# A change to a kernel

A Trainium2 kernel in raw Bass. Each change is traced through the code before it is run; then its result is given, and at the end why.

## The inputs

From the reference program:

~~~python
D_MODEL = 1024
BATCH = 1
SEQ = 1024
DEPTH = 1
MEM_LEN = 256
EXPAND = 2
D_MIX = EXPAND * D_MODEL
GLA_HEADS = 4
GLA_HEAD_K = 128
GLA_HEAD_V = 256
GLA_KEY_WIDTH = GLA_HEADS * GLA_HEAD_K
GLA_VAL_WIDTH = GLA_HEADS * GLA_HEAD_V
GLA_LOWRANK = 16
GLA_GATE_TAU = 16.0
HGRN_HEADS = 4
HGRN_HEAD_DIM = 128
HGRN_WIDTH = HGRN_HEADS * HGRN_HEAD_DIM
LB_FLOOR = 1e-30
XATTN_HEADS = 4
XATTN_HEAD_DIM = 128
XATTN_WIDTH = XATTN_HEADS * XATTN_HEAD_DIM
SPLIT_SIZES = (GLA_KEY_WIDTH, GLA_KEY_WIDTH, GLA_VAL_WIDTH, GLA_LOWRANK,
               HGRN_WIDTH, HGRN_WIDTH, HGRN_WIDTH,
               XATTN_WIDTH,
               D_MIX)
D_IN_PROJ = 6160
CHUNK = 16
NORM_EPS = 1e-6
GRID_W = 64
CTX_LEN = 256
N_MIXERS = 2
N_CONV_LAYERS = (DEPTH + N_MIXERS - 1) // N_MIXERS
N_DELTA_LAYERS = DEPTH // N_MIXERS
CONV_WIDTH = 31
DN_HEADS = 8
DN_HEAD_DIM = D_MODEL // DN_HEADS
DN_SHORT_CONV = 5
DN_CHUNK = 64
N_DIRS = 2
DN_QKV = 3 * D_MODEL
FFN_HIDDEN = 4 * D_MODEL
EPS = 1e-6
def setup_inputs(seed=0):
    out = dict(first_inputs(seed))
    for name, value in second_inputs(seed + 1).items():
        if name != "x":
            out[name + "_2"] = value
    return out
def setup_inputs(seed=0):
    import zlib
    import numpy as np
    out = dict(_drawn_inputs(seed))
    spreads = {}
    factors = {'gla_b_gate': 3.319,
     'norm1_g_2': 8.0,
     'norm2_g_2': 17.492,
     'final_g_2': 19.491,
     'conv_b_pw1_2': 8.0,
     'conv_b_dw_2': 8.0,
     'conv_ln_g_2': 23.051,
     'conv_ln_b_2': 23.63,
     'conv_b_pw2_2': 40.894}
    for name, (base, spread) in spreads.items():
        noise = np.random.default_rng([zlib.crc32(name.encode()), seed]).standard_normal(out[name].shape)
        drawn = base * np.exp(spread * noise) if base else spread * noise
        out[name] = __import__('jax').numpy.asarray(drawn.astype(out[name].dtype))
    for name, factor in factors.items():
        out[name] = (out[name] * factor).astype(out[name].dtype)
    return out
~~~

## The kernel

This version passes the check below. Parts that the changes do not touch are left out, as marked.

~~~python
from contextlib import ExitStack
import numpy as np
import concourse.bass as bass
from concourse import mybir
F32 = mybir.dt.float32
F32R = mybir.dt.float32r
U8 = mybir.dt.uint8
ALU = mybir.AluOpType
ACT = mybir.ActivationFunctionType
AXX = mybir.AxisListType.X
T = 1024
D = 1024
NT = T // 128
KT = D // 128
EPS = 1e-6
SCALE = 128.0 ** -0.5
FLOOR = 1e-30
SEG = 64
NSEG = T // SEG
TAPS = 31
PAD = TAPS // 2
SEGP = SEG + 2 * PAD
NG = 4
GT = 4
HG = 8
NW = 4
# ... lines 27 to 33 stand in the diff
        ("w_dw", 8 * TAPS), ("b_dw", 8), ("ln_g", 8), ("ln_b", 8), ("b_pw2", 8)]
VOFF, _o = {}, 0
for _n, _c in VECS:
    VOFF[_n] = _o
# ... lines 38 to 78 left out
class Queue:
    def __init__(self, sem):
        self.sem, self.ops = sem, []
    def __call__(self, fn, *waits):
        ws = list(flat(waits))
# ... lines 84 to 89 left out
    def dma(self, chan, fn, *waits):
        ws = list(flat(waits))
# ... lines 92 to 96 left out
        self.ops.append((op, chan.sem))
        return Dma(chan.sem, chan.count)
    def number(self):
        n = 0
        for op, sem in self.ops:
            if sem is None and op.needed:
                n += 1
            op.count = n
    def emit(self, eng):
        seen = {}
        for op, dsem in self.ops:
# ... lines 108 to 113 left out
            if dsem is not None:
# ... lines 115 to 122 left out
        self.items, self.n, self.free = items, 0, [None] * len(items)
    def take(self):
        i = self.n % len(self.items)
        self.n += 1
        return i, self.items[i], self.free[i]
def build_program(nc, wall, wmod, xT, memT, vecs, gup, ident_d, masks_d, out, oscr):
    es = ExitStack()
    with es:
# ... lines 131 to 133 left out
        def at(name, cols, dt, off):
            assert off + cols * size[dt] <= END, (name, off + cols * size[dt] - END)
            return nc.alloc_sbuf_tensor_at(name, [128, cols], dt, offset=off)
        def take(name, cols, dt=F32):
            o = base[0]
            base[0] += (cols * size[dt] + 31) // 32 * 32
            return at(name, cols, dt, o)
        hb0 = base[0]
# ... lines 142 to 146 left out
        ident = take("ident", 128)
        ones = take("ones", 128)
        masks = take("masks", 7 * 256, U8)
        vec = take("vec", NV)
        small = take("small", 176)
# ... lines 152 to 155 left out
        K4 = 4096
        BANKS = [es.enter_context(nc.psum_tensor(f"B{i}", [128, 512], F32))[:, :] for i in range(8)]
        def sem(name):
            return es.enter_context(nc.semaphore(name))
        PE, AC, DV, PO, SP = (Queue(sem(f"s_{n}")) for n in ("pe", "act", "dve", "pool", "sp"))
        G, S, O = Ring(BANKS[0:3]), Ring(BANKS[3:6]), Ring(BANKS[6:8])
        def chan(name):
            return Chan(sem(name))
        def vcol(name, i=0):
            o = VOFF[name] + i
            return vec[:, o:o + 1]
# ... lines 167 to 169 left out
        def copy(o, i, *w, scale=None):
            if scale is None:
                return AC(lambda e: e.activation(o, i, ACT.Copy), *w)
            return AC(lambda e: e.activation(o, i, ACT.Copy, scale=scale), *w)
        def act(o, i, f, *w, **kw):
            return AC(lambda e: e.activation(o, i, f, **kw), *w)
        def tt(o, a, b, op, *w, q=None):
            return (q or DV)(lambda e: e.tensor_tensor(o, a, b, op), *w)
        def ts(o, a, s1, s2, op0, op1, *w, q=None):
            if s2 is None:
                return (q or DV)(lambda e: e.tensor_scalar(o, a, s1, None, op0), *w)
            return (q or DV)(lambda e: e.tensor_scalar(o, a, s1, s2, op0, op1), *w)
        def stt(o, a, s, b, op0, op1, *w):
            return DV(lambda e: e.scalar_tensor_tensor(out=o, in0=a, scalar=s, in1=b, op0=op0, op1=op1), *w)
        def mm(o, l, r, st, sp, *w, skip=False):
            return PE(lambda e: e.matmul(o, l, r, start=st, stop=sp, skip_group_check=skip), *w)
# ... lines 186 to 190 left out
        mhalf = small[:, 0:8]
        t_mh = PO(lambda e: e.memset(mhalf, -0.5))
        raw_ch = [chan(f"d_raw{i}") for i in range(NW)]
        n_units = len(UNITS)
        load_tok, split_tok, done_tok = {}, {}, {}
        hi_by = [AC]
        at_unit = [0]
        def u_split():
            q = len(split_tok)
            while len(load_tok) <= q:
                u_load()
            s = slice(q % NW * 1024, q % NW * 1024 + 1024)
            raw, hi, lo = RAW[:, s], WH[:, s], WL[:, s]
            if hi_by[0] is AC:
                th = copy(hi, raw, load_tok[q], done_tok.get(q - NW))
            else:
                th = ts(hi, raw, 1.0, 0.0, ALU.mult, ALU.add, load_tok[q], done_tok.get(q - NW), q=PO)
            tl = tt(lo, raw, hi.bitcast(F32), ALU.subtract, load_tok[q], th, q=PO)
            split_tok[q] = (hi, lo, th, tl)
            now["pool"] += 2.3
# ... lines 211 to 228 left out
        bg, bg2 = [], []
        credit = [0.0]
        rate = [0.5]
        turn = [0]
        def tick(us):
            credit[0] += rate[0] * us
            while credit[0] >= 1.0 and (bg or bg2):
                credit[0] -= 1.0
                step()
            if not (bg or bg2):
                credit[0] = min(credit[0], 1.0)
            now["pe"] += us
            for lane in lanes:
                while lanes[lane] and now[lane] < now["pe"] + AHEAD:
# ... lines 243 to 256 stand in the diff
        def step():
            turn[0] += 1
            lane = bg2 if (bg2 and turn[0] % 2) or not bg else bg
            step_in(lane)
        def step_in(lane):
            try:
                next(lane[0])
            except StopIteration:
                lane.pop(0)
        def drain(upto=0):
            while len(bg) > upto:
                step()
            while bg2 and not upto:
                step_in(bg2)
        PASS = 0.2133
        def gemm(outs, w, wt, rhs, rt, nk):
            hi, lo, th, tl = w
# ... lines 274 to 283 left out
        hbt = {}
        def hb(part, k, h=None):
            o = part * 8 * T + k * T
            return HB[:, o:o + T] if h is None else HB[:, o + h * 512:o + h * 512 + 512]
        def hb_tok(part, k, h):
# ... lines 289 to 298 left out
        def project(kind, evac, before=None):
# ... lines 300 to 314 left out
        def cut(x, h):
            return x[:, h * 512:(h + 1) * 512]
# ... lines 317 to 326 left out
        def by_halves(units, rhs, rt, nk, evac, between=None, outer=False):
            got = [u_get(*kind) for kind, _ in units]
            for h in range(2):
                if outer:
                    bs = [B.take() for _ in got]
                    toks = gemm_units([w for j, *w in got], [(h, bank, free) for i, bank, free in bs], unit_k, rhs, rt, nk)
                    for (j, *w), (kind, tiles), (i, bank, free), tok in zip(got, units, bs, toks):
                        B.free[i] = evac(tiles[0][0], h, bank, tok)
                        if h:
                            u_done(j, tok)
                else:
                    for (j, *w), (kind, tiles) in zip(got, units):
                        for f, wt in tiles:
                            i, bank, free = B.take()
                            tok = gemm([(h, bank, free)], w, wt, rhs, rt, nk)[h]
                            B.free[i] = evac(f, h, bank, tok)
                        if h:
                            u_done(j, tok)
                if h == 0 and between:
                    between()
            return tok
        def sums(acc, tacc, tiles=range(NT), into=None, first=True, last=True):
            i, bank, free = into or S.take()
            for t in tiles:
                tok = mm(bank[:, t:t + 1], acc[:, t * 128:(t + 1) * 128], ones[:, 0:1],
                         first and (into is None or t == tiles[0]), last, tacc, t_ones, free, skip=True)
            return i, bank[:, tiles[0]:tiles[-1] + 1], tok
# ... lines 354 to 357 left out
        def spread(r, tr_, dg, take, *w):
            n = r.shape[1]
            td = tt(dg.rearrange("p (c n) -> p c n", c=n), ident[:, :].unsqueeze(1).to_broadcast([128, n, 128]),
                    r.unsqueeze(2).to_broadcast([128, n, 128]), ALU.mult, tr_, t_ident, *w)
            i, ps, free = take()
            for h in range(n // 4):
                tok = mm(ps[:, h * 512:h * 512 + 512], ones[:, :], dg[:, h * 512:h * 512 + 512], True, True,
                         td, t_ones, free)
            return i, ps, tok
# ... lines 367 to 394 left out
        sqf, ta = [None] * 4, [None, None]
# ... lines 396 to 488 left out
        S = Ring(BANKS[3:5])
        rate[0] = 0.8
        j0, *w0 = u_get("glr")
        j1, *w1 = u_get("gq", 0)
        got = [G.take(), G.take(), G.take(), O.take()]
# ... lines 494 to 514 left out
        G.free[2], O.free[0], O.free[1] = tq0[0], tq0[1], tk0[0]
        S_free = S.free
        S = Ring(BANKS[3:6])
        S.free = S_free + [tk0[1]]
# ... lines 519 to 710 left out
        def values(name, i, vslot):
            ja, *wa = u_get(name, i, 0)
            jb, *wb = u_get(name, i, 1)
            vb = VB[vslot]
            for hf in range(4):
                gi, ps, free = G.take()
                for tl_ in range(2):
                    t = 2 * hf + tl_
                    for k in range(8):
                        hi, lo, th, tl = wa if k < 4 else wb
                        for n, (a, b, tb) in enumerate(((0, hi, th), (1, hi, th), (0, lo, tl))):
                            tok = mm(ps[:, tl_ * 256:(tl_ + 1) * 256], hb(a, k)[:, t * 128:(t + 1) * 128],
                                     b[:, (k % 4) * 256:(k % 4 + 1) * 256], k == 0 and n == 0, k == 7 and n == 2,
                                     tb, hbt[k, 0][a], free)
                        tick(3 * PASS / 2)
                if hf == 3:
                    u_done(ja, tok)
                    u_done(jb, tok)
                for tl_ in range(2):
                    t = 2 * hf + tl_
                    tv = copy(vb[:, t * 256:(t + 1) * 256], ps[:, tl_ * 256:(tl_ + 1) * 256], tok, v_free[vslot], t_R,
                              scale=xr_r[:, t:t + 1])
                G.free[gi] = tv
            return tv
# ... lines 735 to 772 left out
        rate[0] = RATE[0]
        nset = 0
        for h in range(4):
# ... lines 776 to 790 left out
            else:
                project(("gq", h), keep(tqs, q_out), lambda: drain(1))
# ... lines 793 to 816 left out
        ex, pr, om, fl = (lbw[:, 4 * i:4 * i + 4] for i in range(4))
        t1 = tt(ex, lb_, lb_, ALU.subtract, t_vec)
        t1 = act(ex, ex, ACT.Exp, t1)
        t2 = DV(lambda e: e.reciprocal(pr, ex), t1)
        t2 = tt(pr, pr, ex, ALU.mult, t2)
        t2 = tt(ex, pr, pr, ALU.subtract, t2)
        t_fl = ts(fl, ex, FLOOR, None, ALU.max, None, t2)
        t_om = ts(om, ex, -1.0, 1.0, ALU.mult, ALU.add, t2)
        rate[0] = RATE[1]
        for pr_ in range(2):
            got = []
            for i in range(2):
# ... lines 829 to 838 left out
                project(("hq", h), h_out(q, tqs), lambda: drain(1 if i == 0 else 0))
# ... lines 840 to 855 left out
        rate[0] = RATE[2]
        for h in range(4):
# ... lines 858 to 863 left out
            project(("xq", h), xq_out, lambda: drain(1))
# ... lines 865 to 869 left out
        xo = x0 + K4
# ... lines 871 to 875 left out
        MACC = [at(f"MACC{i}", 512, F32, xo + 14 * K4 + i * 2048) for i in range(2)]
        MRAW = at("MODRAW", 1536, F32, xo + 14 * K4 + 4096)
        ga_free, oi_free = [p2_done] * 2, [p2_done] * 2
        mx_free = [p2_done] * 2 + [None] * 3
        oi_ch = [chan("d_oi0"), chan("d_oi1")]
        mx_tok = {}
        def after_cross():
            drain()
# ... lines 884 to 913 left out
        modcol = modv[:, 0:48]
        t_mod = {}
# ... lines 916 to 920 left out
        def mod_load(n):
            if n < 96:
                dst = MRAW[:, n % 3 * 512:n % 3 * 512 + 512]
                mod_tok[n] = SP.dma(mod_ch[n % 3], lambda e: e.dma_start(dst, wmod[n, :, :]), mod_free[n % 3])
        def mod_sum(last=1):
# ... lines 926 to 935 left out
            cs = slice(c * 4, c * 4 + 4)
            S.free[si] = t_mod[c] = tt(modcol[:, cs], bank[:, 0:4], vcols("b_mod", 48)[:, cs], ALU.add, tp)
            mod_st["acc"][c % 2] = tp
        def mods(count):
            mod_sum()
            for n in range(mod_st["n"], min(96, mod_st["n"] + count)):
                c, k = n // 8, n % 8
                src = MRAW[:, n % 3 * 512:n % 3 * 512 + 512]
                acc, old = MACC[c % 2], mod_st["acc"][c % 2]
                if k == 0:
                    t = ts(acc[:, :], src, sc[:, 0:1], None, ALU.mult, None, mod_tok[n], t_sc, old)
                else:
                    t = stt(acc[:, :], src, sc[:, k:k + 1], acc[:, :], ALU.mult, ALU.add, mod_tok[n], old)
                mod_st["acc"][c % 2] = mod_free[n % 3] = t
                mod_load(n + 3)
                if k == 7:
                    mod_st["done"] = (c, t, 0)
            mod_st["n"] = min(96, mod_st["n"] + count)
        x_tok = [None] * 8
        res = [RES[:, f * T:(f + 1) * T] for f in range(8)]
        def rh(f, h):
            return RES[:, f * T + h * 512:f * T + h * 512 + 512]
# ... lines 958 to 964 stand in the diff
            if t_acc[h] is None:
                t_acc[h] = act(acc[:, cs], rh(f, h), ACT.Square, *w, **kw)
                return
            i = sqn["n"] % len(sqn["buf"])
# ... lines 969 to 975 stand in the diff
        ACC2 = at("ACC2", 1024, F32, xo + 3 * K4)
        SQP = [at(f"SQP{i}", 512, F32, xo + i * 2048) for i in range(4)]
        sta, stb = [None, None], [None, None]
        def wo_rhs(g):
            return lambda part, k, h: MX[(4 * g + k) % NM_][part][:, h * 512:(h + 1) * 512]
        def wo_tok(g):
            return lambda part, k, h: mx_tok[4 * g + k, h][part]
# ... lines 983 to 988 stand in the diff
                return t
            return evac
        rate[0] = RATE[3]
        t_sc = act(sc, vcols("c", 8), ACT.Silu, t_vec)
# ... lines 993 to 998 left out
        mod_st["acc"] = [tail[0], tail[0]]
# ... lines 1000 to 1006 left out
        B = Ring(BANKS[0:6])
        B.free = G.free + S.free
        S = O
        R1, R2, RR, W1 = small[:, 80:88], small[:, 88:96], small[:, 96:104], small[:, 104:112]
        DG = at("DG", 1024, F32, xo + 14 * K4)
        TM = [at(f"TM{i}", 512, F32, xo + 6 * K4 + i * 2048) for i in range(4)]
        A1 = small[:, 112:120]
        tm_free, tm_n = [None] * 4, [0]
# ... lines 1015 to 1033 stand in the diff
            t1 = tt(hs(RR, h), hs(R1, h), hs(R1, h), ALU.mult, tr1)
            t2 = tt(hs(R2, h), hs(RR, h), ss2, ALU.mult, t1, tp2)
            S.free[si] = t2
            _, tr2 = inv_root(hs(R2, h), hs(R2, h), D, t2)
            t_rr = tt(hs(RR, h), hs(R1, h), hs(R2, h), ALU.mult, tr2, t2)
# ... lines 1039 to 1048 stand in the diff
        for g in range(NG):
            if g == NG - 1:
                sqn["buf"], sqn["free"] = SQP, [None] * 4
            if g < NG - 1:
# ... lines 1053 to 1055 left out
            else:
                mods(96)
                mod_sum(0)
                ta = ts(A1, modcol[:, 8:16], 1.0, None, ALU.add, None, t_mod[2], t_mod[3])
                ta = tt(A1, A1, vcols("n1", 8), ALU.mult, ta)
                t_w1 = tt(W1, A1, vcols("fin_w", 8), ALU.mult, ta)
# ... lines 1062 to 1065 left out
            for k in range(4):
                mx_free[(4 * g + k) % NM_] = tok
            for e in range(4 * g + 5, min(4 * g + 9, 16)):
                hb_free[0] = mixed(e, B)
                mods(4)
        drain()
        p4 = [None]
        xo = x0
        CO = [at(f"CO{f}", 1024, F32, xo + f * K4) for f in range(8)]
        UPW = NSEG * SEGP
        UP = [at(f"UP{i}", UPW, F32, xo + 8 * K4 + i * UPW * 4) for i in range(4)]
        po = xo + 8 * K4 + 4 * UPW * 4
# ... lines 1078 to 1124 stand in the diff
            tu = []
            for h in range(2):
# ... lines 1127 to 1155 stand in the diff
                lanes_step()
                ufree = up_ring.free[ui]
            up_ring.free[ui] = None
            return ui, up, ufree
        rate[0] = 1.0
        got = [u_get("pa", 0), u_get("pg", 0), u_get("pa", 1)]
        banks = {}
        bg.append(between_blocks(1))
        for h in range(2):
            if h == 1:
                drain()
# ... lines 1167 to 1172 left out
        p4[0] = [rt_[7, 0], rt_[7, 1], hbt[7, 0], hbt[7, 1], tm_free, sqn["free"], sta, stb, t_r1]
        conv_state.update(sg=p4, dve=p4, pool=[p4, p4])
        for i in range(4):
            pads = [seg(UP[i])[:, :, 0:PAD], seg(UP[i])[:, :, PAD + SEG:SEGP]]
            up_ring.free[i] = [DV(lambda e, p=p: e.memset(p, 0.0), p4) for p in pads]
        hi_by[0] = AC
        def product(*kind):
            j, *w = u_get(*kind)
            out_ = []
            for h in range(2):
                i, bank, free = B.take()
# ... lines 1184 to 1189 stand in the diff
            g_b = [banks[1, h] for h in range(2)] if f == 0 else product("pg", f)
            tus = []
            for h in range(2):
                (ai, ab, atok), (gi, gb, gtok) = a_b[h], g_b[h]
                t1 = B.free[gi] = act(cut(SG, h), gb, ACT.Sigmoid, gtok, conv_state["sg"], bias=vcol("b_pw1", 8 + f))
                tu = B.free[ai] = stt(seg(up)[:, 8 * h:8 * h + 8, PAD:PAD + SEG], ab.rearrange("p (s t) -> p s t", s=8),
                                      vcol("b_pw1", f), seg(SG)[:, 8 * h:8 * h + 8, :], ALU.add, ALU.mult,
# ... lines 1197 to 1300 stand in the diff
            i = ev_n[0] % 4
            ev_n[0] += 1
            ev = EV[i]
            t1 = act(ev[:, :], bank, ACT.Identity, tok, ev_free[i], tgb, scale=modcol[:, 16 + f:17 + f],
# ... lines 1305 to 1336 stand in the diff
            hb_half[0] = PE.ops[-1][0]
            hb_free[0] = hb_half[0]
            bg.append(before_mlp(0))
        hb_half = [None]
        tok = by_halves([(("pw2", f), plain(f)) for f in (5, 6, 7)], hb, hb_tok, 8, pw2_evac, first_half_done)
        drain()
        hb_free[0] = tok
        NH = 2 * GT
        HID = [(at(f"HIDH{i}", 1024, F32R, xo + (2 * i) * K4), at(f"HIDL{i}", 1024, F32R, xo + (2 * i + 1) * K4))
               for i in range(NH)]
        RL = at("RL", 512, F32, xo + 2 * NH * K4)
# ... lines 1348 to 1351 left out
        def hid_evac(i, h, bank, tok):
            s = i % NH
            hi, lo = HID[s]
            cs = slice(h * 512, (h + 1) * 512)
            t1 = act(RL[:, :], bank, ACT.Relu, tok, rl_free[0], p6)
            t2 = stt(bank, bank, 0.0, RL[:, :], ALU.max, ALU.mult, t1)
            th = copy(hi[:, cs], bank, t2, hid_free[s], p6)
            tl = tt(lo[:, cs], bank, hi[:, cs].bitcast(F32), ALU.subtract, th, t2, hid_free[s], p6)
# ... lines 1360 to 1362 left out
        FIN = [at(f"FIN{i}", 1024, F32, hb0 + i * K4) for i in range(8)]
        SQ4 = [at(f"SQ4{i}", 512, F32, hb0 + i * 2048) for i in range(4)]
        ACC4, DG4 = FIN[2], FIN[3]
        st4 = [None, None]
        t_w1 = None
        def w2_rhs(g):
            return lambda part, k, h: HID[(GT * g + k) % NH][part][:, h * 512:(h + 1) * 512]
        def w2_tok(g):
            return lambda part, k, h: hid_tok[GT * g + k, h][part]
        def w2_evac(g):
# ... lines 1373 to 1378 stand in the diff
            return evac
        R4 = small[:, 160:168]
# ... lines 1381 to 1388 stand in the diff
                yield
            si, Rb, tR = spread(hs(R4, h), tr_, DG4[:, h * 512:(h + 1) * 512], S.take, hb_free[0])
            for k in range(8):
                t1 = stt(rh(k, h), rh(k, h), vcol("fin_g", k), Rb, ALU.mult, ALU.mult, tR, rt_[k, h], st4[h])
                outs.append(SP.dma(o_ch[8 * h + k], lambda e, k=k: e.dma_start(
                    out[k * 128:(k + 1) * 128, h * 512:(h + 1) * 512], rh(k, h)), t1))
        bg.append(before_mlp(1))
        got = [u_get("w1", i) for i in range(3)]
        held = []
        for h in range(2):
            if h == 1:
                drain()
# ... lines 1401 to 1411 left out
        for i in range(3, GT):
            t_w1 = one_unit(("w1", i), plain(i), hb, hb_tok, 8, hid_evac)
        for g in range(HG):
            if g + 1 < HG:
                for i in range(GT):
                    n = (g + 1) * GT + i
                    t_w1 = one_unit(("w1", n), plain(n), hb, hb_tok, 8, hid_evac)
                for j2 in range(4):
                    tok = one_unit(("w2", g, j2), pair(j2), w2_rhs(g), w2_tok(g), GT, w2_evac(g))
            else:
# ... lines 1422 to 1426 left out
                drain()
                bg.append(last_norm(1))
                drain()
# ... lines 1430 to 1454 left out
    kv, pw1, pw2 = f["w_mem_kv"][0], f["conv_w_pw1_2"][0], f["conv_w_pw2_2"][0]
    w1, w2 = f["mlp_w1_2"][0], f["mlp_w2_2"][0]
    OFF = {}
    at = 0
# ... lines 1459 to 1496 left out
    parts = {"norm_w": f["norm_w"], "b_gate": f["gla_b_gate"], "gla_nw": f["gla_norm_w"], "lb": f["hgrn_lower_bounds"],
             "hgrn_nw": f["hgrn_norm_w"], "mem_nw": f["mem_norm_w"], "x_nw": f["xattn_norm_w"],
             "fin_w": f["final_norm_w"], "c": f["c_2"], "b_mod": f["b_mod_2"], "n1": f["norm1_g_2"],
             "n2": f["norm2_g_2"], "fin_g": f["final_g_2"], "b_pw1": f["conv_b_pw1_2"], "b_dw": f["conv_b_dw_2"],
             "ln_g": f["conv_ln_g_2"], "ln_b": f["conv_ln_b_2"], "b_pw2": f["conv_b_pw2_2"]}
# ... lines 1502 to 1504 left out
    ident = np.eye(128, dtype=np.float32)
# ... lines 1506 to 1525 left out
~~~

## The check

Each version is built for the chip and then run in the instruction-level simulator with its race detector on. The run must end, and the outputs must be finite and agree with the reference within bounds. A version can fail by a data race, a semaphore race, a deadlock, NaN or inf, wrong values, a read of memory that it has not written, or a refusal by the build. The simulator fills memory that was never written with NaN and refuses most reads of bytes that still belong to an earlier tile.

## Change 1, to the kernel above

~~~diff
--- before.py
+++ after.py
@@ -27,7 +27,7 @@
 RATE = [0.9, 1.1, 2.0, 1.5, 0.85]
 WAIT = [3, 9, 3]
 CONV = ["dve", "pool", "dve", "dve", "pool", "dve", "dve", "pe"]
-LN_AT = 14
+BY_HALVES, FROM_MEAN, MEAN_OF, STAT_AT = (4, 6), (6,), (0, 1, 2), (10, 14, 18, 22)
 AHEAD = 2.5
 VECS = [("norm_w", 8), ("b_gate", 4), ("gla_nw", 2), ("lb", 4), ("hgrn_nw", 1), ("mem_nw", 8), ("x_nw", 1),
         ("fin_w", 8), ("c", 8), ("b_mod", 48), ("n1", 8), ("n2", 8), ("fin_g", 8), ("b_pw1", 16),
@@ -243,14 +243,15 @@
                     lane_step(lane)
         lanes = {"dve": [], "pool": []}
         now = {"pe": 0.0, "dve": 0.0, "pool": 0.0}
-        COST = {"dve": 1.2, "pool": 2.35}
         def lane_add(lane, work):
             if not lanes[lane]:
                 now[lane] = max(now[lane], now["pe"])
             lanes[lane].append(work)
         def lane_step(lane):
-            now[lane] += COST[lane]
-            step_in(lanes[lane])
+            try:
+                now[lane] += next(lanes[lane][0])
+            except StopIteration:
+                lanes[lane].pop(0)
         def lanes_step():
             lane = min((x for x in lanes if lanes[x]), key=lambda x: now[x])
             lane_step(lane)
@@ -958,7 +959,11 @@
         rt_ = {}
         def load_res(f):
             rt_[f, 0] = rt_[f, 1] = SP.dma(x_ch[f], lambda e, f=f: e.dma_start(res[f], xT[:, f, :]), p2_done, tail[0])
-        sqn = {"free": [None] * 4, "n": 0, "buf": None}
+        sqn = {"free": [None] * 4, "n": 0, "buf": None, "late": []}
+        def add_late():
+            for f in sqn["late"]:
+                f()
+            sqn["late"] = []
         def add_sq(acc, f, h, t_acc, *w, scale=None):
             kw = {} if scale is None else {"scale": scale}
             cs = slice(h * 512, (h + 1) * 512)
@@ -969,7 +974,9 @@
             sqn["n"] += 1
             b = sqn["buf"][i]
             q = act(b[:, :], rh(f, h), ACT.Square, *w, sqn["free"][i], **kw)
-            sqn["free"][i] = t_acc[h] = tt(acc[:, cs], acc[:, cs], b[:, :], ALU.add, q, t_acc[h])
+            def add():
+                sqn["free"][i] = t_acc[h] = tt(acc[:, cs], acc[:, cs], b[:, :], ALU.add, q, t_acc[h])
+            sqn["late"].append(add)
         def pair(j2):
             return [(2 * j2 + ff, lambda a, k, ff=ff: a[:, k * 256 + ff * 128:k * 256 + ff * 128 + 128]) for ff in range(2)]
         ACC1 = at("ACC1", 1024, F32, xo + 2 * K4)
@@ -983,6 +990,7 @@
         def wo_evac(g):
             def evac(f, h, bank, tok):
                 t = rt_[f, h] = tt(rh(f, h), rh(f, h), bank, ALU.add, tok, rt_[f, h])
+                add_late()
                 if g == NG - 1:
                     add_sq(ACC1, f, h, sta, t, ga_free, oi_free)
                     add_sq(ACC2, f, h, stb, t, ga_free, oi_free, scale=vcol("fin_w", f))
@@ -1015,19 +1023,27 @@
         hb_free = [None]
         def hs(x, h):
             return x[:, 4 * h:4 * h + 4]
-        def modulated(k, h, TM, scol, shift, Rb, tR, *w):
-            i = tm_n[0] % len(TM)
-            tm_n[0] += 1
-            tm = TM[i]
-            t1 = stt(tm[:, :], rh(k, h), scol, Rb, ALU.mult, ALU.mult, tR, tm_free[i], rt_[k, h], *w)
-            th = act(hb(0, k, h), tm[:, :], ACT.Identity, t1, hb_free[0], bias=shift)
-            tl = stt(hb(1, k, h), tm[:, :], shift, hb(0, k, h).bitcast(F32), ALU.add, ALU.subtract, t1, th, hb_free[0])
-            tm_free[i] = tl
-            hbt[k, h] = (th, tl)
-            return t1
+        def modulated(h, TM, scol, shift, Rb, tR, *w):
+            low = None
+            for k in range(8):
+                i = tm_n[0] % len(TM)
+                tm_n[0] += 1
+                tm, sh = TM[i], shift[:, k:k + 1]
+                t1 = stt(tm[:, :], rh(k, h), scol[:, k:k + 1], Rb, ALU.mult, ALU.mult, tR, tm_free[i], rt_[k, h], *w)
+                if low:
+                    low()
+                th = act(hb(0, k, h), tm[:, :], ACT.Identity, t1, hb_free[0], bias=sh)
+                def low(k=k, tm=tm, sh=sh, i=i, t1=t1, th=th):
+                    tl = stt(hb(1, k, h), tm[:, :], sh, hb(0, k, h).bitcast(F32), ALU.add, ALU.subtract, t1, th, hb_free[0])
+                    tm_free[i] = tl
+                    hbt[k, h] = (th, tl)
+                if k == 7:
+                    low()
+                yield t1
         def between_blocks(h):
-            for _ in range(WAIT[0]):
+            for _ in range(WAIT[0] + h):
                 yield
+            add_late()
             si, ss, tp = sums(ACC1, sta[h], range(4 * h, 4 * h + 4))
             S.free[si], tr1 = inv_root(hs(R1, h), ss, D, tp)
             si, ss2, tp2 = sums(ACC2, stb[h], range(4 * h, 4 * h + 4))
@@ -1039,10 +1055,8 @@
             for _ in range(WAIT[1]):
                 yield
             si, Rb, tR = spread(hs(RR, h), t_rr, DG[:, h * 512:(h + 1) * 512], S.take, mod_st["acc"])
-            for k in range(8):
-                if k:
-                    yield
-                t1 = modulated(k, h, TM, W1[:, k:k + 1], modcol[:, k:k + 1], Rb, tR, t_w1, t_mod[0], t_mod[1], mx_free[1])
+            for t1 in modulated(h, TM, W1, modcol[:, 0:8], Rb, tR, t_w1, t_mod[0], t_mod[1], mx_free[1]):
+                yield
             S.free[si] = t1
             t_r1[h] = tr1
         t_r1 = [None] * 2
@@ -1078,47 +1092,67 @@
         SG = CO[7]
         PR = [at(f"PR{i}", 1024, F32, po + i * K4) for i in range(3)]
         UPH, UPL = at("UPH", UPW, F32R, hb0), at("UPL", UPW, F32R, hb0 + UPW * 4)
-        DGH = [at(f"DGH{i}", 128, F32R, hb0 + 12 * 1024 + i * 1024) for i in range(4)]
-        DGL = [at(f"DGL{i}", 128, F32R, hb0 + 12 * 1024 + i * 1024 + 512) for i in range(4)]
-        WTH, WTL = at("WTH", 32, F32R, hb0 + 4 * K4), at("WTL", 32, F32R, hb0 + 4 * K4 + 128)
-        M6B, DG6 = at("M6B", 1024, F32, hb0 + 5 * K4), at("DG6", 1024, F32, hb0 + 6 * K4)
-        YT = [at(f"YT{i}", 1024, F32, hb0 + (8 + i) * K4) for i in range(3)]
+        DGH = [at(f"DGH{i}", 128, F32R, hb0 + (12 + i) * 1024) for i in range(TAPS)]
+        DGL = [at(f"DGL{i}", 128, F32R, hb0 + (12 + i) * 1024 + 512) for i in range(TAPS)]
+        WTH, WTL = at("WTH", 32, F32R, hb0 + 43 * 1024), at("WTL", 32, F32R, hb0 + 43 * 1024 + 128)
+        DG6 = [at(f"DG6{h}", 512, F32, hb0 + (44 + 4 * h) * 1024) for h in range(2)]
+        DGR1 = [at(f"DGR1{h}", 512, F32, hb0 + (52 + 4 * h) * 1024) for h in range(2)]
+        YT = [at(f"YT{i}", 512, F32, hb0 + (46 + 4 * i) * 1024) for i in range(4)]
+        M3B = [at(f"M3B{h}", 512, F32, hb0 + (60 + 2 * h) * 1024) for h in range(2)]
+        R1B = at("R1B", 1024, F32, xo + 17 * K4 + 2048)
         def seg(b):
             return b[:, :].rearrange("p (s t) -> p s t", s=NSEG)
         up_ring = Ring(UP)
-        co_tok = [None] * 8
+        co_tok = {}
         conv_state = {}
         def tap(up, k):
             return seg(up)[:, :, k:k + SEG]
         def wcol(f, k):
             return vcol("w_dw", f * TAPS + k)
+        def parts(f):
+            return [(0, 8), (8, 16)] if f in BY_HALVES else [(0, 16)]
+        def finished(f, a, b, t):
+            for h in range(a // 8, b // 8):
+                co_tok[f, h] = t
         def conv_dve(f, ui, up, tu):
-            co, other = seg(CO[f]), seg(PR[2])
-            ta = DV(lambda e: e.tensor_scalar(co, tap(up, 0), wcol(f, 0), vcol("b_dw", f), ALU.mult, ALU.add), tu, p4)
-            tb = DV(lambda e: e.tensor_scalar(other, tap(up, 1), wcol(f, 1), None, ALU.mult), tu, conv_state["dve"])
-            for k in range(2, TAPS):
-                yield
-                dst = co if k % 2 == 0 else other
-                t = stt(dst, tap(up, k), wcol(f, k), dst, ALU.mult, ALU.add, ta if k % 2 == 0 else tb)
-                if k % 2 == 0:
-                    ta = t
+            for a, b in parts(f):
+                co, other = seg(CO[f])[:, a:b, :], seg(PR[2])[:, a:b, :]
+                def src(k):
+                    return tap(up, k)[:, a:b, :]
+                cost = 1.2 if b - a == 16 else 0.67
+                ta = DV(lambda e: e.tensor_scalar(co, src(0), wcol(f, 0), vcol("b_dw", f), ALU.mult, ALU.add), tu, p4)
+                if f in FROM_MEAN:
+                    m = M3B[a // 8][:, :].rearrange("p (s t) -> p s t", s=8)
+                    tb = stt(other, src(1), wcol(f, 1), m, ALU.mult, ALU.subtract, tu, conv_state["dve"], ln["mb"])
                 else:
-                    tb = t
+                    tb = DV(lambda e: e.tensor_scalar(other, src(1), wcol(f, 1), None, ALU.mult), tu, conv_state["dve"])
+                for k in range(2, TAPS):
+                    yield cost
+                    dst = co if k % 2 == 0 else other
+                    t = stt(dst, src(k), wcol(f, k), dst, ALU.mult, ALU.add, ta if k % 2 == 0 else tb)
+                    if k % 2 == 0:
+                        ta = t
+                    else:
+                        tb = t
+                conv_state["dve"] = t2 = tt(co, co, other, ALU.add, ta, tb)
+                finished(f, a, b, t2)
+                yield cost
             up_ring.free[ui] = t
-            co_tok[f] = tt(co, co, other, ALU.add, ta, tb)
-            conv_state["dve"] = co_tok[f]
         def conv_pool(f, ui, up, tu):
-            co = seg(CO[f])
-            t = act(co, tap(up, 0), ACT.Identity, tu, p4, scale=wcol(f, 0), bias=vcol("b_dw", f))
-            for k in range(1, TAPS):
-                i = k % 2
-                tp_ = act(seg(PR[i]), tap(up, k), ACT.Copy, tu, conv_state["pool"][i], scale=wcol(f, k))
-                t = tt(co, co, seg(PR[i]), ALU.add, tp_, t, q=PO)
-                conv_state["pool"][i] = t
-                yield
+            n = 0
+            for a, b in parts(f):
+                co = seg(CO[f])[:, a:b, :]
+                t = act(co, tap(up, 0)[:, a:b, :], ACT.Identity, tu, p4, scale=wcol(f, 0), bias=vcol("b_dw", f))
+                for k in range(1, TAPS):
+                    i, n = n % 2, n + 1
+                    pr = seg(PR[i])[:, a:b, :]
+                    tp_ = act(pr, tap(up, k)[:, a:b, :], ACT.Copy, tu, conv_state["pool"][i], scale=wcol(f, k))
+                    t = tt(co, co, pr, ALU.add, tp_, t, q=PO)
+                    conv_state["pool"][i] = t
+                    yield 2.35 * (b - a) / 16
+                finished(f, a, b, t)
             up_ring.free[ui] = tp_
-            co_tok[f] = t
-        def conv_pe(f, up, tus, free_hb, at_tap):
+        def pe_operands(f, up, tus, free_hb):
             w = vcols("w_dw", 8 * TAPS)[:, f * TAPS:(f + 1) * TAPS]
             tw = copy(WTH[:, 0:TAPS], w, t_vec, free_hb)
             twl = tt(WTL[:, 0:TAPS], w, WTH[:, 0:TAPS].bitcast(F32), ALU.subtract, tw)
@@ -1127,29 +1161,22 @@
                 sl = slice(h * UPW // 2, (h + 1) * UPW // 2)
                 th = copy(UPH[:, sl], up[:, sl], tus, free_hb)
                 tu.append((th, tt(UPL[:, sl], up[:, sl], UPH[:, sl].bitcast(F32), ALU.subtract, th)))
-            got = [B.take() for _ in range(2)]
-            dfree = [None] * 4
+            return tw, twl, tu
+        diag = {}
+        def conv_pe(f, h, tw, twl, tu, at_tap):
+            i, bank, free = B.take()
             for k in range(TAPS):
-                dh, dl = DGH[k % 4], DGL[k % 4]
-                tdh = act(dh[:, :], ident[:, :], ACT.Copy, tw, dfree[k % 4], scale=WTH[:, k:k + 1].bitcast(F32))
-                tdl = act(dl[:, :], ident[:, :], ACT.Copy, twl, dfree[k % 4], scale=WTL[:, k:k + 1].bitcast(F32))
-                for n, (d, u, td) in enumerate(((dh, UPH, tdh), (dh, UPL, tdh), (dl, UPH, tdl))):
-                    for h in range(2):
-                        tok = mm(got[h][1], d[:, :], tap(u, k)[:, h * 8:(h + 1) * 8, :], k == 0 and n == 0,
-                                 k == TAPS - 1 and n == 2, td, tu[h], got[h][2])
-                dfree[k % 4] = tok
-                tick(6 * PASS)
+                if k not in diag:
+                    diag[k] = (act(DGH[k][:, :], ident[:, :], ACT.Copy, tw, scale=WTH[:, k:k + 1].bitcast(F32)),
+                               act(DGL[k][:, :], ident[:, :], ACT.Copy, twl, scale=WTL[:, k:k + 1].bitcast(F32)))
+                tdh, tdl = diag[k]
+                for n, (d, u, td) in enumerate(((DGH[k], UPH, tdh), (DGH[k], UPL, tdh), (DGL[k], UPH, tdl))):
+                    tok = mm(bank, d[:, :], tap(u, k)[:, h * 8:(h + 1) * 8, :], k == 0 and n == 0,
+                             k == TAPS - 1 and n == 2, td, tu[h], free)
+                tick(3 * PASS)
                 if k in at_tap:
                     at_tap[k]()
-            return got, tok
-        DGR1 = at("DGR1", 1024, F32, hb0 + 7 * K4)
-        R1B = at("R1B", 1024, F32, xo + 17 * K4 + 2048)
-        t_r1b = []
-        def first_norm_rows():
-            for h in range(2):
-                i, Rb, tR = spread(hs(R1, h), t_r1[h], cut(DGR1, h), S.take, last_pw1)
-                t_r1b.append(copy(cut(R1B, h), Rb, tR, p4))
-                S.free[i] = t_r1b[-1]
+            return i, bank, tok
         def take_up():
             ui, up, ufree = up_ring.take()
             while ufree is None:
@@ -1184,6 +1211,95 @@
                 out_.append((i, bank, gemm([(h, bank, free)], w, unit_k, hb, hb_tok, 8)[h]))
             u_done(j, out_[1][2])
             return out_
+        M3, DL, RV, D2, DR = (small[:, 120 + 8 * i:128 + 8 * i] for i in range(5))
+        ln = {"n": 0, "bank": None, "open": [True, True], "v": [None, None]}
+        y_free = [None] * 4
+        y_tok = {}
+        def first_mean():
+            while not all((f, h) in co_tok for f in MEAN_OF for h in range(2)):
+                lanes_step()
+            into = B.take()
+            for f in MEAN_OF:
+                i, ss, tp = sums(CO[f], [co_tok[f, 0], co_tok[f, 1]], range(8), into, f == MEAN_OF[0], f == MEAN_OF[-1])
+            ln["mu"] = B.free[into[0]] = ts(M3, into[1][:, 0:8], 1.0 / (len(MEAN_OF) * 128), None, ALU.mult, None, tp)
+        def mean_rows(free_hb):
+            ln["mb"] = []
+            for h in range(2):
+                i, Rb, tR = spread(hs(M3, h), ln["mu"], DG6[h][:, :], B.take, free_hb)
+                B.free[i] = copy(M3B[h][:, :], Rb, tR, free_hb)
+                ln["mb"].append(B.free[i])
+        def first_norm_rows():
+            for h in range(2):
+                i, Rb, tR = spread(hs(R1, h), t_r1[h], DGR1[h][:, :], S.take, last_pw1)
+                S.free[i] = copy(cut(R1B, h), Rb, tR, p4)
+                t_r1b.append(S.free[i])
+        t_r1b = []
+        def shift(f, h):
+            c = cut(CO[f], h)
+            y_tok[f, h] = tt(c, c, M3B[h][:, :], ALU.subtract, ln["mb"], co_tok[f, h])
+        def shifts(tiles):
+            for f in tiles:
+                for h in range(2):
+                    shift(f, h)
+                    yield 0.6
+        def stats(f, h, last=False):
+            i = ln["n"] % 4
+            ln["n"] += 1
+            y, src, bank = YT[i], cut(CO[f], h), ln["bank"][h][1]
+            q = act(y[:, :], src, ACT.Square, y_tok[f, h], y_free[i], last_pw1)
+            for c, a, t in ((4, src, y_tok[f, h]), (0, y, q)):
+                if c and f in MEAN_OF:
+                    continue
+                for n in range(4):
+                    tp = mm(bank[:, c + n:c + n + 1], a[:, n * 128:(n + 1) * 128], ones[:, 0:1], ln["open"][h], last,
+                            t, ln["bank"][h][2], skip=True)
+                    ln["open"][h] = False
+            y_free[i] = ln["v"][h] = tp
+        def both_stats(f):
+            while not all((f, h) in y_tok for h in range(2)):
+                lanes_step()
+            for h in range(2):
+                stats(f, h)
+        def last_stats(h, pe_bank):
+            while not all((f, h) in co_tok for f in range(7)):
+                lanes_step()
+            for f in (4, 5):
+                shift(f, h)
+            y_tok[6, h] = co_tok[6, h]
+            i, bank, t_pe = pe_bank
+            y_tok[7, h] = B.free[i] = stt(cut(CO[7], h), bank, vcol("b_dw", 7), M3B[h][:, :], ALU.add, ALU.subtract,
+                                          t_pe, ln["mb"], conv_state["sg"])
+            for f in (4, 5, 6, 7):
+                stats(f, h, f == 7)
+        lo_ = xo + 8 * K4
+        DGV, DGD = [DG6[0], at("DGV", 512, F32, lo_)], [DGR1[0], at("DGD", 512, F32, lo_ + 2048)]
+        z_tok = {}
+        def normed(h):
+            bank = ln["bank"][h][1]
+            t1 = ts(hs(DL, h), bank[:, 4:8], 1.0 / D, None, ALU.mult, None, ln["v"][h])
+            t2 = S.free[ln["bank"][h][0]] = ts(hs(RV, h), bank[:, 0:4], 1.0 / D, EPS, ALU.mult, ALU.add, ln["v"][h])
+            t1 = tt(hs(D2, h), hs(DL, h), hs(DL, h), ALU.mult, t1)
+            t2 = tt(hs(RV, h), hs(RV, h), hs(D2, h), ALU.subtract, t1, t2)
+            t_rv = PO(lambda e: e.tensor_tensor(hs(RV, h), hs(RV, h), mhalf[:, 0:4], ALU.pow), t2, t_mh)
+            t_dr = tt(hs(DR, h), hs(DL, h), hs(RV, h), ALU.mult, t_rv)
+            for _ in range(WAIT[2]):
+                yield
+            free = [list(co_tok.values()), t_pe] if h else [ln["mb"], t_r1b]
+            ri, Rb, tR = spread(hs(RV, h), t_rv, DGV[h][:, :], B.take, free)
+            di, Db, tD = spread(hs(DR, h), t_dr, DGD[h][:, :], B.take, free)
+            for f in range(8):
+                c = cut(CO[f], h)
+                t1 = tt(c, c, Rb, ALU.mult, tR, y_tok[f, h], ln["v"][h])
+                t2 = tt(c, c, Db, ALU.subtract, tD, t1)
+                z_tok[f, h] = act(c, c, ACT.Silu, t2, scale=vcol("ln_g", f), bias=vcol("ln_b", f))
+                if h:
+                    split_z(f, h)
+                yield
+            B.free[ri], B.free[di] = t1, t2
+        def split_z(f, h):
+            th = copy(hb(0, f, h), cut(CO[f], h), z_tok[f, h], hb_free[0])
+            tl = tt(hb(1, f, h), cut(CO[f], h), hb(0, f, h).bitcast(F32), ALU.subtract, th, hb_free[0], q=PO)
+            hbt[f, h] = (th, tl)
         for f in range(8):
             ui, up, ufree = take_up()
             a_b = [banks[2 * f, h] for h in range(2)] if f < 2 else product("pa", f)
@@ -1197,104 +1313,46 @@
                                       atok, t1, ufree)
                 tus.append(tu)
             conv_state["sg"] = tus
+            now["dve"] += 1.4
             if CONV[f] != "pe":
-                now["dve"] += 1.4
                 lane_add(CONV[f], {"dve": conv_dve, "pool": conv_pool}[CONV[f]](f, ui, up, tus))
         last_pw1 = g_b[1][2]
         hi_by[0] = PO
-        M6, DL, RV, D2, DR = (small[:, 120 + 8 * i:128 + 8 * i] for i in range(5))
-        ln = {"y": [last_pw1] * 3, "n": 0}
-        vsum, dsum = [], []
-        def first_mean():
-            vsum.extend(S.take())
-            dsum.extend(S.take())
-            while not all(co_tok[:6]):
-                lanes_step()
-            into = B.take()
-            for f in range(6):
-                i, ss, tp = sums(CO[f], co_tok[f], range(8), into, f == 0, f == 5)
-            ln["mu"] = B.free[into[0]] = ts(M6, into[1][:, 0:8], 1.0 / (6 * 128), None, ALU.mult, None, tp)
-        def shift_rows():
-            ln["m6b"] = []
-            for h in range(2):
-                i, Rb, tR = spread(hs(M6, h), ln["mu"], cut(DG6, h), B.take, last_pw1)
-                B.free[i] = copy(cut(M6B, h), Rb, tR, last_pw1)
-                ln["m6b"].append(B.free[i])
-        def squares(f, t_y, h=None):
-            i = ln["n"] % 3
-            ln["n"] += 1
-            ws = range(2) if h is None else (h,)
-            src, y = (CO[f][:, :], YT[i][:, :]) if h is None else (cut(CO[f], h), cut(YT[i], h))
-            q = act(y, src, ACT.Square, t_y, ln["y"][i])
-            for t in [4 * hh + n for hh in ws for n in range(4)]:
-                ln["v"] = tp = mm(vsum[1][:, t:t + 1], YT[i][:, t * 128:(t + 1) * 128], ones[:, 0:1],
-                                  f == 0 and t == 0, f == 7, q, vsum[2], skip=True)
-            ln["y"][i] = tp
-        def shifted(f):
-            co_tok[f] = tt(CO[f][:, :], CO[f][:, :], M6B[:, :], ALU.subtract, ln["m6b"], ln["mu"], co_tok[f], q=PO)
-        sched = {LN_AT - 8: first_norm_rows, LN_AT: first_mean, LN_AT + 2: lambda: (shift_rows(), shifted(0), shifted(1))}
-        for f in range(2, 6):
-            sched[LN_AT + 3 + 2 * (f - 2)] = lambda f=f: (shifted(f), squares(f - 2, co_tok[f - 2]))
-        pe_banks, t_pe = conv_pe(7, up, tus, last_pw1, sched)
+        pe_ops = pe_operands(7, up, tus, last_pw1)
+        first_mean()
+        ln["bank"] = None
+        def means_out():
+            mean_rows(last_pw1)
+            lanes["dve"].insert(1, shifts(range(4)))
+        def take_sums():
+            first_norm_rows()
+            ln["bank"] = [S.take(), S.take()]
+        sched = {1: means_out, 4: take_sums}
+        for f in range(4):
+            sched[STAT_AT[f]] = lambda f=f: both_stats(f)
+        rate[0] = 1.0
+        b0 = conv_pe(7, 0, *pe_ops, sched)
+        last_stats(0, b0)
+        bg.append(normed(0))
+        b1 = conv_pe(7, 1, *pe_ops, {})
+        t_pe = b1[2]
         while lanes["dve"] or lanes["pool"]:
             lanes_step()
-        squares(4, co_tok[4])
-        squares(5, co_tok[5])
-        c6 = co_tok[6]
-        done = [[], []]
-        for f in (6, 7):
-            for h in range(2):
-                ch_ = cut(CO[f], h)
-                if f == 6:
-                    t = tt(ch_, ch_, cut(M6B, h), ALU.subtract, ln["m6b"], c6)
-                else:
-                    i, bank, _ = pe_banks[h]
-                    t = B.free[i] = stt(ch_, bank, vcol("b_dw", 7), cut(M6B, h), ALU.add, ALU.subtract, t_pe,
-                                        ln["m6b"], conv_state["sg"])
-                done[h].append(t)
-        for f in (6, 7):
-            for h in range(2):
-                t = done[h][f - 6]
-                for c in range(4 * h, 4 * h + 4):
-                    td_ = mm(dsum[1][:, c:c + 1], CO[f][:, c * 128:(c + 1) * 128], ones[:, 0:1],
-                             f == 6 and c == 0, f == 7, t, dsum[2], skip=True)
-                squares(f, t, h)
-        co_tok[6], co_tok[7] = [done[h][0] for h in range(2)], [done[h][1] for h in range(2)]
-        c_all = list(co_tok)
-        lo_ = xo + 8 * K4
-        DGV = at("DGV", 1024, F32, lo_)
-        DGD = at("DGD", 1024, F32, lo_ + K4)
-        ZT = [at(f"ZT{i}", 512, F32, lo_ + 2 * K4 + i * 2048) for i in range(6)]
-        t1 = S.free[dsum[0]] = ts(DL, dsum[1][:, 0:8], 1.0 / D, None, ALU.mult, None, td_)
-        t2 = S.free[vsum[0]] = ts(RV, vsum[1][:, 0:8], 1.0 / D, EPS, ALU.mult, ALU.add, ln["v"])
-        t1 = tt(D2, DL, DL, ALU.mult, t1)
-        t2 = tt(RV, RV, D2, ALU.subtract, t1, t2)
-        t_rv = PO(lambda e: e.tensor_tensor(RV, RV, mhalf, ALU.pow), t2, t_mh)
-        t_dr = tt(DR, DL, RV, ALU.mult, t_rv)
-        hb_free[0] = [last_pw1, t_pe, ln["v"], c_all]
-        zf, n_z = [c_all] * 6, 0
-        sp = [[spread(hs(RV, h), t_rv, cut(DGV, h), B.take, c_all), spread(hs(DR, h), t_dr, cut(DGD, h), B.take, c_all)]
-              for h in range(2)]
-        for h in range(2):
-            (ri, Rb, tR), (di, Db, tD) = sp[h]
-            for f in range(8):
-                ch_, i = cut(CO[f], h), n_z % 6
-                z = ZT[i]
-                n_z += 1
-                t1 = tt(ch_, ch_, Rb, ALU.mult, tR, co_tok[f])
-                t2 = tt(ch_, ch_, Db, ALU.subtract, tD, t1)
-                t3 = act(z[:, :], ch_, ACT.Silu, t2, zf[i], scale=vcol("ln_g", f), bias=vcol("ln_b", f))
-                th = copy(hb(0, f, h), z[:, :], t3, hb_free[0])
-                tl = tt(hb(1, f, h), z[:, :], hb(0, f, h).bitcast(F32), ALU.subtract, th, hb_free[0], q=PO)
-                zf[i] = tl
-                hbt[f, h] = (th, tl)
-            B.free[ri], B.free[di] = t1, t2
-        p5 = [hbt[7, 0], hbt[7, 1], t2, t3]
+        drain()
+        last_stats(1, b1)
+        while len(split_tok) < len(load_tok):
+            u_split()
+        hb_free[0] = [last_pw1, t_pe, ln["v"]]
+        for f in range(8):
+            split_z(f, 0)
+        bg.append(normed(1))
+        conv_done = [list(co_tok.values()), list(y_tok.values()), t_pe, conv_state["pool"]]
+        p5 = [conv_done]
         GBV = small[:, 136:144]
         tgb = tt(GBV, modcol[:, 16:24], vcols("b_pw2", 8), ALU.mult, t_mod[4], t_mod[5])
-        ACC3 = at("ACC3", 1024, F32, xo)
-        sqn["buf"], sqn["free"], sqn["n"] = [at(f"SQ3{i}", 512, F32, xo + K4 + i * 2048) for i in range(4)], [p5] * 4, 0
-        EV = [at(f"EV{i}", 512, F32, xo + 3 * K4 + i * 2048) for i in range(4)]
+        ACC3 = at("ACC3", 1024, F32, xo + 10 * K4)
+        sqn["buf"], sqn["free"], sqn["n"] = [at(f"SQ3{i}", 512, F32, xo + 11 * K4 + i * 2048) for i in range(4)], [p5] * 4, 0
+        EV = [at(f"EV{i}", 512, F32, xo + 13 * K4 + i * 2048) for i in range(4)]
         ev_free, ev_n = [p5] * 4, [0]
         st3 = [None, None]
         def pw2_evac(f, h, bank, tok):
@@ -1305,32 +1363,35 @@
                      bias=GBV[:, f:f + 1])
             t2 = stt(rh(f, h), rh(f, h), vcol("fin_w", f), cut(R1B, h), ALU.mult, ALU.mult, t_r1b, rt_[f, h])
             ev_free[i] = rt_[f, h] = tt(rh(f, h), rh(f, h), ev[:, :], ALU.add, t1, t2)
+            add_late()
             add_sq(ACC3, f, h, st3, rt_[f, h], p5)
             return t1
         R3, A2 = small[:, 160:168], small[:, 168:176]
         ta = ts(A2, modcol[:, 32:40], 1.0, None, ALU.add, None, t_mod[8], t_mod[9])
         t_a2 = tt(A2, A2, vcols("n2", 8), ALU.mult, ta)
-        DG3 = at("DG3", 1024, F32, xo + 5 * K4)
-        TN = [at(f"TN{i}", 512, F32, xo + 6 * K4 + i * 2048) for i in range(4)]
+        DG3 = at("DG3", 1024, F32, xo + 15 * K4)
+        TN = [at(f"TN{i}", 512, F32, xo + i * 2048) for i in range(4)]
         def before_mlp(h):
-            for _ in range(WAIT[0]):
+            for _ in range(WAIT[0] + h):
                 yield
+            add_late()
             si, ss, tp = sums(ACC3, st3[h], range(4 * h, 4 * h + 4))
             S.free[si], tr_ = inv_root(hs(R3, h), ss, D, tp)
             for _ in range(WAIT[2]):
                 yield
             si, Rb, tR = spread(hs(R3, h), tr_, DG3[:, h * 512:(h + 1) * 512], S.take, p5)
-            for k in range(8):
-                if k:
-                    yield
-                t1 = modulated(k, h, TN, A2[:, k:k + 1], modcol[:, 24 + k:25 + k], Rb, tR, t_a2, t_mod[6], t_mod[7], p5)
+            for t1 in modulated(h, TN, A2, modcol[:, 24:32], Rb, tR, t_a2, t_mod[6], t_mod[7], p5):
+                yield
             S.free[si] = t1
             mlp_in[h] = t1
         mlp_in = [None, None]
         def plain(f):
             return [(f, unit_k)]
         rate[0] = 1.0
-        tok = by_halves([(("pw2", f), plain(f)) for f in range(3)], hb, hb_tok, 8, pw2_evac, outer=True)
+        def normed_all():
+            drain()
+            p5[0] = [conv_done, list(hbt.values()), list(z_tok.values())]
+        tok = by_halves([(("pw2", f), plain(f)) for f in range(3)], hb, hb_tok, 8, pw2_evac, normed_all, True)
         for f in (3, 4):
             one_unit(("pw2", f), plain(f), hb, hb_tok, 8, pw2_evac)
         def first_half_done():
@@ -1373,6 +1434,7 @@
             def evac(f, h, bank, tok):
                 t = rt_[f, h] = stt(rh(f, h), bank, modcol[:, 40 + f:41 + f], rh(f, h), ALU.mult, ALU.add, tok,
                                     t_mod[10], t_mod[11], rt_[f, h], mlp_in)
+                add_late()
                 if g == HG - 1:
                     add_sq(ACC4, f, h, st4, t, hb_free[0])
                 return t
@@ -1381,8 +1443,9 @@
         o_ch = [chan(f"d_out{i}") for i in range(16)]
         outs = []
         def last_norm(h):
-            for _ in range(WAIT[0]):
+            for _ in range(WAIT[0] + h):
                 yield
+            add_late()
             si, ss, tp = sums(ACC4, st4[h], range(4 * h, 4 * h + 4))
             S.free[si], tr_ = inv_root(hs(R4, h), ss, D, tp)
             for _ in range(WAIT[2]):
~~~

### Trace

1. The hunks, in order.
- Constants: `LN_AT` goes; `BY_HALVES = (4, 6)`, `FROM_MEAN = (6,)`, `MEAN_OF`, `STAT_AT` come.
- Lanes: each generator now yields its own cost.
- `add_sq`: the add into the accumulator is put on `sqn["late"]` and run by `add_late()`.
- `modulated`: becomes a generator over k that delays the low half by one tile.
- `between_blocks`: waits `WAIT[0] + h`, then calls `add_late()`.
- HB scratch: 31 `DGH`/`DGL` pairs, split `DG6`/`DGR1`, four `YT`, `M3B`.
- `conv_dve`, `conv_pool`: loop over `parts(f)`; `co_tok` is keyed `(f, h)`.
- `conv_pe`: one half per call, diagonals kept in `diag`.
- Layer norm: `stats`, `last_stats`, `normed`, `split_z`; two S banks are held for sums.
- pw2, MLP and last norm: new offsets, `add_late()` calls, `normed_all`.

2. HB layout. UPW = 16 × 94 = 1504 columns, 6016 bytes; UPH and UPL end at 12032, below 12 × 1024. DGH/DGL fill KiB 12 to 43. WTH and WTL lie at KiB 43, DG6 at 44–46 and 48–50, YT at 46–48, 50–52, 54–56 and 58–60, DGR1 at 52–54 and 56–58, M3B at 60–64. HB is 2 × 8 × 4 KiB = 64 KiB. Nothing overlaps, and the writes are ordered after `last_pw1`: the diagonals and WTL through `tw`, UPL through `th`, the others by a direct wait.

3. Late adds. Can a square buffer be reused before its late add has set `free`? `wo_evac` calls `add_late()` before its next two `add_sq` calls, and four buffers rotate, so every `sqn["free"][i]` is current at reuse. Before each `sums`, `between_blocks`, `before_mlp` and `last_norm` call `add_late()`. This closes.

4. `modulated`. `low` for k−1 is called before `def low` for k rebinds it, and its values are default arguments. With four TM buffers, `tm_free[i]` for tile k−4 has been set by tile k. Tile 7 is flushed at once. This closes.

5. Lane order: can tile 6 start before `ln["mb"]` exists? DVE has tiles 0, 2, 3, 5, 6, with 30 steps of 1.2 each for a full tile. `take_up` for f = 7 needs UP3, freed by tile 3, so tiles 0 to 3 are done by then (tile 1 freed UP1 for f = 5). From tile 0's lane to the end of tile 7's products PE counts about 10 + 6 × 20.5 = 133, and `now["dve"]` also takes 1.4 per tile, so DVE stands about half-way into tile 5. `means_out` runs at tap 1 and inserts `shifts` at position 1, before tile 6. `mb` is there in time.

6. PSUM banks. Both S banks are taken at tap 4 by `take_sums`, after `first_norm_rows` has released its two. `normed(h)` sets `S.free` for each, and the next S user printed on this path, `before_mlp(0)`, is appended only after `normed_all` has drained. In `stats` the start flag is set once per bank, on the first matmul. The Trainium skill's PSUM page states that such a matmul clears the written bits of the whole bank in the quadrants it writes, so the other columns overwrite at first and add afterwards. This closes.

7. `conv_dve`, the constant operands first. For f = 6, `parts(6)` is `[(0, 8), (8, 16)]`. The loop sets `co, other = seg(CO[f])[:, a:b, :], seg(PR[2])[:, a:b, :]` and defines `src(k)` over `a` and `b`. M3B viewed with s = 8 gives [128, 8, 64], matching `other`. `stt` gets its operands as call arguments, which are evaluated at the call.

8. The first instruction of each half is different: `ta = DV(lambda e: e.tensor_scalar(co, src(0), wcol(f, 0), vcol("b_dw", f), ALU.mult, ALU.add), tu, p4)`. When is this lambda run? `Queue.__call__(self, fn, *waits)` receives no engine; `emit(self, eng)` walks `self.ops` later, after `number()`, with the engine. The older code agrees: `DV(lambda e, p=p: e.memset(p, 0.0), p4)` binds its loop variable by default argument. The lambda therefore runs after the generator has finished.

9. What do `co`, `a` and `b` then hold? They are cells of one generator frame, shared by both trips.
- Trip 1 (a, b = 0, 8) queues lambda A.
- Trip 2 rebinds `a, b = 8, 16` and `co` to segments 8 to 15, then queues lambda B.
- At emission both A and B read `co = seg(CO[6])[:, 8:16, :]`, and `src(0)` gives `tap(up, 0)[:, 8:16, :]`.

So both tap-0 instructions write columns 512 to 1023 of CO[6]. No printed instruction of this convolution writes the tap-0 product and bias to columns 0 to 511. The other lambda, for `tb`, is in the `else` branch; tile 6 takes the `FROM_MEAN` branch through `stt`, so `other` is right.

10. Who reads the missing half? At k = 2 of trip 1, `t = stt(dst, src(k), wcol(f, k), dst, ALU.mult, ALU.add, ta ...)` has `dst = co`, evaluated at the call, hence segments 0 to 7 of CO[6]. It reads columns 0 to 511 before anything has written them under the name CO6. CO6 lies at xo + 6 × K4. `TM` lies at `xo + 6 * K4 + i * 2048`, so TM0 covers exactly those first 2048 bytes, and the `modulated` calls of `between_blocks` wrote TM0. The accumulate reads bytes that still belong to TM0.

11. Could this be a race first? Lambda A still waits on `tu` and `p4`, and `p4[0]` holds `tm_free`. The k = 2 read waits on `ta`, so it is ordered after TM's last use. A's misplaced write in segments 8 to 15 comes before trip 2 on the same queue, and B overwrites it. The fault is an unwritten read, not an unordered one.

12. Do the other halved or looped closures have the same shape? `conv_pool` for tile 4 uses `act` and `tt` helpers, whose arguments are bound per call, so both halves are right. Tiles 0, 2, 3 and 5 have one trip. `conv_pe` goes through `act` and `mm`. `normed` has a lambda over `h`, but `h` is a parameter that does not change. Only tile 6 is hit.

13. The new tail. `ACC3` (xo + 40960), SQ3, EV and DG3 lie over UP and PR bytes; `p5 = [conv_done]` carries every `co_tok`, `t_pe` and the pool tokens. `DGV[1]` and `DGD[1]` end at xo + 36864, below ACC3. TN lies over CO[0] and CO[1] and waits on `p5` after `normed_all` has put in the `z_tok` and `hbt` tokens. This closes.

14. Weighing. The tile-6 read is certain on every schedule, because the late binding is decided in Python and not by timing. It comes in mid-convolution, before any output. Were the read allowed, the values of channels 768 to 895 for the first 512 positions would be wrong, which is the lesser candidate. The forecast is a refused read of CO[6]'s first half, whose bytes TM0 still owns.

Verdict before the run: it reads memory that it has not written, or goes out of bounds (chance of passing: 4 in 100).

### Result

The version read memory that it had not written, or went out of bounds.

~~~text
RuntimeError: Attempt to read data for sbuf tensor CO6_134 (id: 91) accessed memory that's potentially conflicting with
  - MXL0_105 (line 136, 
~~~

## Trying a fix

Steps 8 to 10 found this: CO6_134 (id: 91) is tile 6's half-unwritten output. Line 136 is the allocation in `at`. The printed owner is MXL0_105, not step 10's TM0; the message is cut there. Each trip needs its own operands bound at queueing.

~~~diff
--- before.py
+++ after.py
@@ -1121,10 +1121,10 @@
                     return tap(up, k)[:, a:b, :]
                 cost = 1.2 if b - a == 16 else 0.67
-                ta = DV(lambda e: e.tensor_scalar(co, src(0), wcol(f, 0), vcol("b_dw", f), ALU.mult, ALU.add), tu, p4)
+                ta = ts(co, src(0), wcol(f, 0), vcol("b_dw", f), ALU.mult, ALU.add, tu, p4)
                 if f in FROM_MEAN:
                     m = M3B[a // 8][:, :].rearrange("p (s t) -> p s t", s=8)
                     tb = stt(other, src(1), wcol(f, 1), m, ALU.mult, ALU.subtract, tu, conv_state["dve"], ln["mb"])
                 else:
-                    tb = DV(lambda e: e.tensor_scalar(other, src(1), wcol(f, 1), None, ALU.mult), tu, conv_state["dve"])
+                    tb = ts(other, src(1), wcol(f, 1), None, ALU.mult, None, tu, conv_state["dve"])
                 for k in range(2, TAPS):
                     yield cost
~~~

The helper `ts` receives `co` and `src(0)` as evaluated arguments, so tile 6's two tap-0 writes cover segments 0 to 7 and 8 to 15. The same form removes the latent capture of `other`. Queue, waits, instruction count and memory total stay as they were. The remaining risk is a second fault in the code that the stopped run never reached: the layer norm sums, the early `split_z` writes over HB scratch, or the new tail offsets. Their printed waits appear sufficient, so passing is likely. Chance of passing: 84 in 100.

The patched version gave wrong values.

~~~text
output 0 (1, 1024, 1024): relative error 4.858e-02 (under 2e-2 is asked for); farthest at (0, 791, 694): -11.026129722595215 for -21.782861709594727
~~~

### A second try, on top of the first

The refused read is gone, so the first cause was right; another fault that it hid now shows. `RV` is `small[:, 136:144]`, from `120 + 8 * i` with i = 2, and `GBV` is the same slice. Formerly `RV` was dead when `tgb` filled `GBV`. Now `bg.append(normed(1))` only queues the generator: `tgb` is issued first, and later ticks make `normed(1)` write `hs(RV, 1)`, columns 140 to 143. `pw2_evac` then takes reciprocal roots as the bias of tiles 4 to 7. Channel 694 of the message is in tile 5. `GBV` needs columns that stay untouched. `M3`, columns 120 to 127, is last read in `mean_rows`, whose copies in `ln["mb"]` complete after that read. `GBV` can take them, with that wait.

~~~diff
--- before.py
+++ after.py
@@ -1349,6 +1349,6 @@
         conv_done = [list(co_tok.values()), list(y_tok.values()), t_pe, conv_state["pool"]]
         p5 = [conv_done]
-        GBV = small[:, 136:144]
-        tgb = tt(GBV, modcol[:, 16:24], vcols("b_pw2", 8), ALU.mult, t_mod[4], t_mod[5])
+        GBV = small[:, 120:128]
+        tgb = tt(GBV, modcol[:, 16:24], vcols("b_pw2", 8), ALU.mult, t_mod[4], t_mod[5], ln["mb"])
         ACC3 = at("ACC3", 1024, F32, xo + 10 * K4)
         sqn["buf"], sqn["free"], sqn["n"] = [at(f"SQ3{i}", 512, F32, xo + 11 * K4 + i * 2048) for i in range(4)], [p5] * 4, 0
~~~

With `GBV` in columns 120 to 127, `normed(1)` writes only `DL`, `RV`, `D2` and `DR`, columns 128 to 159, and the pw2 biases survive. `R3` and `A2` start at 160. The wait on `ln["mb"]` orders the new write after both readers of `M3` and points only backwards, so it adds no deadlock. What remains is a left-out user of those columns or another wrong value in the tail; the channel named by the message fits this overlap well. Chance of passing: 91 in 100.

The patched version passed the check.

The run confirms both repairs together in the simulator; the patched version was not run on a chip. The two faults are cured, with every part of the change kept. The wait on `ln["mb"]` in `tgb` adds no order: the `stt` of tile 6 that takes it as a wait stands earlier in the same `DV` queue. The `ts` form of `tb` has no effect on today's single-trip tiles, so the pass does not prove it.

## Why change 1 failed

The first rule is late binding: a lambda queued in a generator reads its names at emission, after both trips of tile 6. It comes from the code. Before the change each `conv_dve` generator bound `co` and `other` once, which protected these lines.

The second rule is that scratch may be reused only when the old owner's last write and last read have been issued, not merely appended as a generator. `RV` and `GBV` share columns, and each wait follows the order in which the Python code issues instructions. Before the change the whole norm was issued before `tgb`, so `RV` had no later writer.

A chip would be harmed by the first fault: the first half would accumulate onto leftover bytes (code; not run). It would be harmed by the second as well, since `tgb` and the later write to `RV` go through one queue in that order (code; not run).

The trace in hindsight. Steps 8 to 10 decided the first run, by the late binding. Step 10 is false on "TM0 covers exactly those first 2048 bytes": TM was placed with `xo = x0 + K4`, CO after `xo = x0`, so TM0 starts at x0 + 7 × K4, under CO7, while CO6 starts at x0 + 6 × K4. Step 10's last sentence and step 14's "whose bytes TM0 still owns" fall with it. Step 11 rests on the same owner.

Step 5's PE times rest on the left-out `gemm`.

Step 13 says "This closes" of the tail, but compares only the buffers at `xo` offsets and passes over the columns of `small`, where `GBV` lies on `RV`. The second run showed that fault. The unwritten read had stopped the first run before it, and the patched version moves `GBV` to `small[:, 120:128]`.

To carry over. When a queued lambda is emitted later and a change wraps its creation in a loop, check every name it reads for rebinding before emission. When buffers are matched by offset, check which value the base variable held at each allocation. When straight-line work becomes a background generator, check every slice it writes or reads against code issued after the append, small scratch columns included.
